# A change to a kernel

A Trainium2 kernel in Tile. Each change is traced through the code before it is run; then its result is given, and at the end why.

## The inputs

From the reference program:

~~~python
D_MODEL = 1024
BATCH = 1
SEQ = 1024
DEPTH = 2
N_A = DEPTH // 2
N_B = DEPTH - N_A
EXPAND = 2
A_WIDTH = EXPAND * D_MODEL
POOL_WINDOWS = (2, 4, 8, 16)
N_POOL_GROUPS = len(POOL_WINDOWS)
GROUP_WIDTH = A_WIDTH // N_POOL_GROUPS
HEAD_DIM = 64
N_HEADS = D_MODEL // HEAD_DIM
N_KV_HEADS = max(1, N_HEADS // 8)
GQA_GROUPS = N_HEADS // N_KV_HEADS
B_WIDTH = N_HEADS * HEAD_DIM
WINDOW = 128
BLOCK = 128
N_BUCKETS = 32
MAX_DISTANCE = 128
EPS = 1e-6
NEG_INF = -1e30
kernel_name = "yoco_pool_swa_sink_hybrid"
_drawn_inputs = setup_inputs
def setup_inputs(seed: int = 0) -> dict:
    key = jax.random.key(seed)
    ks = jax.random.split(key, 18)
    D, E, GW = D_MODEL, A_WIDTH, GROUP_WIDTH
    nrm = jax.random.normal
    f32 = jnp.float32
    return {
        "x": nrm(ks[0], (BATCH, SEQ, D), f32),
        "c": nrm(ks[1], (BATCH, D), f32),
        "norm_g": 1.0 + 0.05 * nrm(ks[2], (DEPTH, D), f32),
        "ada_w": 0.5 * D ** -0.5 * nrm(ks[3], (DEPTH, D, 3 * D), f32),
        "ada_b": 0.02 * nrm(ks[4], (DEPTH, 3 * D), f32),
        "a_w_in": D ** -0.5 * nrm(ks[5], (N_A, D, 2 * E), f32),
        "a_w_group": GW ** -0.5 * nrm(ks[6], (N_A, N_POOL_GROUPS, GW, GW), f32),
        "a_scale": 1.0 + 0.1 * nrm(ks[7], (N_A, E), f32),
        "a_w_out": E ** -0.5 * nrm(ks[8], (N_A, E, D), f32),
        "kv_norm_g": 1.0 + 0.05 * nrm(ks[9], (D,), f32),
        "kv_ada_w": 0.5 * D ** -0.5 * nrm(ks[10], (D, 2 * D), f32),
        "kv_ada_b": 0.02 * nrm(ks[11], (2 * D,), f32),
        "w_kv": D ** -0.5 * nrm(ks[12], (D, 2 * N_KV_HEADS * HEAD_DIM), f32),
        "b_w_in": D ** -0.5 * nrm(ks[13], (N_B, D, 2 * B_WIDTH), f32),
        "b_sinks": 0.5 * nrm(ks[14], (N_B, N_HEADS), f32),
        "b_w_out": B_WIDTH ** -0.5 * nrm(ks[15], (N_B, B_WIDTH, D), f32),
        "rel_bias": 0.5 * nrm(ks[16], (N_BUCKETS, N_HEADS), f32),
        "final_g": 1.0 + 0.05 * nrm(ks[17], (D,), f32),
    }
def setup_inputs(seed=0):
    import zlib
    import numpy as np
    out = dict(_drawn_inputs(seed))
    spreads = {}
    factors = {'norm_g': 3.9,
     'ada_b': 3.756,
     'a_scale': 2.896,
     'kv_norm_g': 8.0,
     'kv_ada_b': 8.0,
     'b_sinks': 64.0,
     'rel_bias': 3.267}
    for name, (base, spread) in spreads.items():
        noise = np.random.default_rng([zlib.crc32(name.encode()), seed]).standard_normal(out[name].shape)
        drawn = base * np.exp(spread * noise) if base else spread * noise
        out[name] = __import__('jax').numpy.asarray(drawn.astype(out[name].dtype))
    for name, factor in factors.items():
        out[name] = (out[name] * factor).astype(out[name].dtype)
    return out
~~~

## The kernel

This version passes the check below. Parts that the changes do not touch are left out, as marked.

~~~python
from contextlib import ExitStack
import sys
import numpy as np
from einops import rearrange as _rearrange
import concourse.bacc as _bacc
import concourse.bass as bass
import concourse.tile as _tile
from concourse import mybir
from concourse.bass_utils import run_bass_kernel_spmd as _run
from concourse.masks import make_identity
from concourse._compat import with_exitstack
F32 = mybir.dt.float32
# ... lines 13 to 16 left out
P = 128
D = 1024
T = 1024
H = 512
KT = D // P
WINDOWS = (2, 4, 8, 16)
EPS = 1e-6
NEG = -1e30
PAD = 16
C_ADAB, C_NG, C_KVB, C_KVG, C_ASC, C_FG, C_SINK = 0, 48, 64, 80, 88, 104, 112
NPACK = 128
LAGS = (6.2, 8.0)
GAPS = (6.9, 6.9, 6.6, 6.6, 6.6, 6.6, 6.6, 6.6)
FIRST = 3.2
PREP = (2.6, 4.0, 2.5)
FINISH = (1.0, 0.0)
# ... lines 33 to 41 stand in the diff
def lies(t):
    return t.rearrange("p (b c) -> p b c", b=2)
def apart(t):
    return t.rearrange("p (c b) -> p b c", b=2)
def moving(t):
    return t.rearrange("p (b c) -> p c b", b=2)
def lies_by_block(t):
    return t.rearrange("p (a b c) -> p a b c", b=2, c=P // 2)
def apart_by_block(t):
    return t.rearrange("p (a c b) -> p a b c", b=2, c=P // 2)
def moving_by_block(t):
# ... lines 53 to 62 left out
PE, ACT, DVE, POOL, SP = ENGINES.values()
LAG = {PE: 0.25, ACT: 0.15, DVE: 0.12, POOL: 0.12, SP: 0.0}
class Tile:
    def __init__(self, home, steps, on):
        self.home, self.steps, self.on = home, steps, on
    def cut(self, on, name, *args, **kw):
        return Tile(self.home, (*self.steps, (name, args, kw)), on)
    def __getitem__(self, i):
        first, *rest = i if isinstance(i, tuple) else (i,)
        if self.on.shape[0] == 4 and first != slice(None):
            a, b, _ = first.indices(P)
            first = slice(a // 32, -(-b // 32))
        return self.cut(self.on[(first, *rest)], "__getitem__", i)
    def rearrange(self, how, **kw):
        return self.cut(_rearrange(self.on, how, **kw), "rearrange", how, **kw)
    def bitcast(self, dtype):
        return self.cut(self.on, "bitcast", dtype)
    def unsqueeze(self, i):
        return self.cut(np.expand_dims(self.on, i), "unsqueeze", i)
    def broadcast_to(self, shape):
        return self.cut(self.on, "broadcast_to", shape)
    def real(self):
        t = self.home.real()
        for name, args, kw in self.steps:
            t = getattr(t, name)(*args, **kw)
        return t
    def columns(self):
        return self.on.size // self.on.shape[0]
class Home:
    def __init__(self, pool, shape, dtype, kw):
# ... lines 93 to 95 left out
        self.on = np.arange(rows * int(np.prod(shape[1:]))).reshape(rows, *shape[1:])
        self.ring = pool.rings.setdefault(kw["tag"], []) if "tag" in kw else None
        self.bufs = kw.get("bufs", pool.bufs)
    def real(self):
        if self.tile is None:
            self.tile = self.pool.pool.tile(self.shape, self.dtype, **self.kw)
        return self.tile
    def place(self):
        if self.ring is None or self.placed:
# ... lines 105 to 127 left out
        self.work, self.pool, self.bufs, self.rings = work, pool, bufs, {}
    def tile(self, shape, dtype, **kw):
        home = Home(self, shape, dtype, kw)
        if not self.work.noting:
            home.place()
            home.real()
        return Tile(home, (), home.on)
# ... lines 135 to 147 left out
class Work:
# ... lines 149 to 159 left out
    def add(self, engine, name, frame, f, args, kw):
        self.count += 1
        line, file = frame.f_lineno, frame.f_code.co_filename
        outs = [kw["out"] if "out" in kw else args[0], kw.get("accum_out")]
        tiles = [a for a in (*args, *kw.values()) if isinstance(a, Tile)]
# ... lines 165 to 173 left out
        n.tiles = tiles
# ... lines 175 to 184 left out
def cost(engine, name, out, tiles, op):
    n = out.columns() if isinstance(out, Tile) else 0
    more = "scalar_tensor" in name or len(tiles) > 2 and engine == ACT
# ... lines 188 to 203 left out
def in_list(notes, begin):
# ... lines 205 to 230 left out
    def sooner(n, now):
        late = max(0.0, free[PE] - queue[-1].want) if queue else 0.0
# ... lines 233 to 247 left out
    for _ in notes:
# ... lines 249 to 264 left out
        (queue.pop() if n.engine == PE else waiting[n.engine].remove(n))
# ... lines 266 to 272 left out
        for m in n.next:
            left[m] -= 1
            m.ready = max(m.ready, n.done + (n.lag if m.engine != n.engine else 0.0))
            if not left[m] and m.engine != PE:
                waiting[m.engine].append(m)
    return sorted(notes, key=lambda n: (n.begin, n.at))
@with_exitstack
def trunk(ctx, tc, xT, x_again, c, pack, ada_first, ada_rest, wu0_in, wg0_in, wa, wg, wao, wkv,
# ... lines 281 to 283 left out
    def pool(name, bufs, on=ctx, **kw):
        return Pool(nc, on.enter_context(tc.tile_pool(name=name, bufs=bufs, **kw)), bufs)
# ... lines 286 to 288 left out
    hp = pool("hpool", 8)
    sp = pool("small", 2)
# ... lines 291 to 293 left out
    def bank(tag):
        return pp.tile([P, H], F32, tag=tag, name="ps_" + tag, bufs=BANKS[tag])
# ... lines 296 to 300 left out
    def half(q):
        return slice(q * H, (q + 1) * H)
    pk = cp.tile([P, NPACK], F32, name="pk")
    xt, xk = [], []
    def new_x():
        xt[:] = [xp.tile([P, 2, T], F32, tag="x", name="x", bufs=4) for _ in range(KT // 2)]
        xk[:] = [xt[k // 2][:, k % 2, :] for k in range(KT)]
# ... lines 308 to 332 left out
    def split_w(raw):
        wh = wp.tile([P, 1024], F32R, tag="wh", name="wh")
        nc.scalar.copy(out=wh, in_=raw)
        wl = wp.tile([P, 1024], F32R, tag="wl", name="wl")
        nc.vector.tensor_sub(out=wl, in0=raw, in1=wh.bitcast(F32))
        return wh, wl
    def fetch(*srcs):
        r = []
        for src in srcs:
            r.append(wp.tile([P, 1024], F32, tag="raw", name="raw"))
            nc.sync.dma_start(r[-1], src)
        return r
    def load_w(src):
        return split_w(*fetch(src))
    kept_w, turns = {}, [0]
    def keep(key, hi, lo, queue=nc.sync):
        kept_w[key] = [kp.tile([P, 1024], F32, name="kw") for _ in range(2)]
        for dst, src in zip(kept_w[key], (hi, lo)):
            queue.dma_start(dst, src.bitcast(F32))
# ... lines 352 to 355 left out
    def rstd_stats(sq, n, more=None):
# ... lines 357 to 377 left out
            sqh[q] = sp.tile([P, H], F32, tag="xn", name="sqh", bufs=5)
            nc.scalar.activation(sqh[q], xs, AF.Square)
        else:
            sq_t[n, q] = sp.tile([P, H], F32, tag="xn", name="sq", bufs=5)
            nc.scalar.activation(sq_t[n, q], xs, AF.Square)
    def square_a(n, q, add=None):
        if n:
            (add or nc.vector).tensor_add(out=sqh[q], in0=sqh[q], in1=sq_t.pop((n, q)))
    def square_add(n, q, add=None):
        square_s(n, q)
        square_a(n, q, add)
    def dense_mm(ps, w, off, acts, k, n):
        lh, ll = w[0][:, off + k * P:off + (k + 1) * P], w[1][:, off + k * P:off + (k + 1) * P]
        mm(ps, lh, acts(k, 0), start=k == 0, stop=False)
        mm(ps, lh, acts(k, 1), start=False, stop=False)
        mm(ps, ll, acts(k, 0), start=False, stop=k == n - 1)
    def passes(ps, w, off, acts, n, start=True, stop=True):
        ks = list(range(n)) if isinstance(n, int) else n
        for k in ks:
            lh = w[0][:, off + k * P:off + (k + 1) * P]
            ll = w[1][:, off + k * P:off + (k + 1) * P]
            for s, (lhs, hl) in enumerate(((lh, 0), (lh, 1), (ll, 0))):
                for q, p in ps:
                    mm(p, lhs, acts(k, hl, q), start=start and k == ks[0] and s == 0,
                       stop=stop and k == ks[-1] and s == 2)
    with ExitStack() as sa:
        ap = pool("apool", 1, sa)
        def tmp(n=PAD + T):
            return ap.tile([P, 2 * PAD + T], F32, tag="tmp", name="tmp", bufs=3)[:, :n]
        def unit(name, dtype=F32R, shape=(P, 2, 2, H)):
            return ap.tile(list(shape), dtype, tag="h", name=name, bufs=6)
        slots_at = []
        def slot(name):
            if not slots_at:
                slots_at.append(ap.tile([P, SLOT_FILL], F32, name="fill2"))
            return ap.tile([P, 2, H], F32R, tag="wo", name=name, bufs=4)
        dp = pool("dram", 1, sa, space=bass.MemoryType.DRAM)
        first_t = unit("first", F32, (P, 2, T))
        cact = ap.tile([P, T], F32, name="cact")
        raw0 = wp.tile([P, 1024], F32, tag="raw", name="raw")
        def ada_dot(raw, ca, col, bcol):
            nc.vector.tensor_tensor_reduce(
                out=raw, in0=raw, in1=ca, scale=0.5, scalar=pk[:, bcol:bcol + 1],
                op0=ALU.mult, op1=ALU.add, accum_out=adac[:, col:col + 1])
        rest_cols = ([(16 + i, C_ADAB + 16 + i) for i in range(8)]
                     + [(48 + i, C_KVB + i) for i in range(16)]
                     + [(24 + i, C_ADAB + 24 + i) for i in range(24)])
        rest_at = [0]
        def ada_step():
            if rest_at[0] < len(rest_cols):
                i = rest_at[0]
                raw = tmp()[:, :T]
                nc.sync.dma_start(raw, ada_rest[i])
                ada_dot(raw, cact, *rest_cols[i])
                rest_at[0] += 1
# ... lines 433 to 439 left out
        second_t = ap.tile([P, 2, T], F32, tag="szu", name="second", bufs=1)
# ... lines 441 to 444 left out
        raws, ads = {}, {}
        def fetch_c(ci):
            nc.sync.dma_start(wgr[:, ci, :], wg0_in[ci])
            if ci:
                raws[ci] = (wp.tile([P, 1024], F32, tag="raw", name="raw") if ci == 1
# ... lines 450 to 461 left out
        def split_wg(ci):
            raw, hi, lo = wgr[:, ci, :], *[t[:, ci, :] for t in wgs]
            nc.scalar.copy(out=hi, in_=raw)
            nc.vector.tensor_sub(out=lo, in0=raw, in1=hi.bitcast(F32))
        def split_wu(ci, cols=slice(0, T), high=nc.scalar.copy):
            if len(wus) <= ci:
                wus.append(hp.tile([P, 2, T], F32R, tag="h", name="wu"))
# ... lines 469 to 472 left out
        def join_mm(m, ps, ci, passes=(0, 1, 2)):
# ... lines 474 to 493 left out
        def block(k, q):
            c, i = k // 4, k % 4
            if (q, c) == (1, 0):
                if (k, q) not in blk_k:
                    t = slot("a21")
                    blk_k[k, q] = t[:, 0, :], t[:, 1, :]
            elif (k, q) not in blk_k:
                if (q, c, i // 2) not in blk:
                    blk[q, c, i // 2] = hp.tile([P, 2, 2, H], F32R, tag="h", name="ha")
                t = blk[q, c, i // 2]
                blk_k[k, q] = t[:, i % 2, 0, :], t[:, i % 2, 1, :]
            return blk_k[k, q]
# ... lines 506 to 509 left out
        def first_h(k, q):
            a, b, h, _ = first_parts(k, q)
# ... lines 512 to 514 left out
        def first_l(k, q):
            _, b, h, l = first_parts(k, q)
# ... lines 517 to 519 left out
        def first_mm(k, q, passes=(0, 1, 2)):
# ... lines 521 to 523 left out
            order = [(s, i) for s in passes for i in range(4)]
            if (k, q) == (KT - 1, 1):
                order.sort(key=lambda e: e[1])
            for s, i in order:
                w, hl = ((0, 0), (1, 0), (0, 1))[s]
# ... lines 529 to 580 left out
        nc.scalar.activation(ctanh, cact, AF.Tanh, scale=0.5)
# ... lines 582 to 625 left out
        nc.scalar.copy(out=rbs[0], in_=bc)
# ... lines 627 to 639 left out
        nc.scalar.copy(out=rbs[1], in_=bc)
# ... lines 641 to 646 left out
        late = [0]
# ... lines 648 to 667 left out
        def next_bank():
            i = ring[0]
            ring[0] += 1
            return bank(("d", "tp", "d", "o", "d", "S", "d", "S")[i % 8])
# ... lines 672 to 702 left out
        def pool_split(g, ct, u):
            cur = pooled(g, u)
            p = pts[ct] = xp.tile([P, 2, T], F32R, tag="x", name="p", bufs=4)
            hi, lo = p[:, 0, :], p[:, 1, :]
            nc.scalar.copy(out=hi, in_=cur)
            nc.vector.tensor_sub(out=lo, in0=cur, in1=hi.bitcast(F32))
        sums_t = [[], [], [], []]
        def sum_part(i, j, hl):
            return sums_t[i][j // 2][:, j % 2, hl, :]
        def block_sums(j):
            if j % 2 == 0:
                for i in range(4):
                    sums_t[i].append(hp.tile([P, 2, 2, H], F32R, tag="h", name="hs") if i == 0
                                     else unit("hs"))
# ... lines 717 to 720 left out
            add, sub = ALU.add, ALU.subtract
            parts = ((0, f22, f21, bs, f22, add, add), (2, f21, f11, None, f21, None, sub),
                     (1, f11, f22, b1, f11, sub, sub), (3, f12, f12, b2, f11, add, sub))
            for i, s, a, shift, b, op0, op1 in parts:
                if shift is None:
# ... lines 726 to 729 left out
                nc.scalar.copy(out=sum_part(i, j, 0), in_=s)
            for i, s, *_ in parts:
                nc.vector.tensor_sub(out=sum_part(i, j, 1), in0=s,
                                     in1=sum_part(i, j, 0).bitcast(F32))
        def weight_parts(raws):
            ws = [None] * 7
            def new(i):
                t = (wp.tile([P, 2, H], F32R, tag=("wh", "wl")[i in (1, 5)], name="ws")
                     if i in (0, 1, 4, 5) else slot("ws"))
                ws[i] = t
            for i in (0, 1, 2, 6, 3, 4, 5):
                new(i)
            full = lambda: sp.tile([P, H], F32, tag="xn", name="tw", bufs=5)
            b11, b21 = raws[0][:, half(0)], raws[0][:, half(1)]
            b12, b22 = raws[1][:, half(0)], raws[1][:, half(1)]
            def split(i, src):
                nc.scalar.copy(out=ws[i][:, 0, :], in_=src)
                nc.vector.tensor_sub(out=ws[i][:, 1, :], in0=src, in1=ws[i][:, 0, :].bitcast(F32))
# ... lines 748 to 752 left out
            yield ws
# ... lines 754 to 756 left out
            yield ws
# ... lines 758 to 760 left out
            yield ws
            split(4, diff(b22, b12))
            split(5, b22)
            split(6, t4)
            yield ws
        def weight_blocks(raws):
            return list(weight_parts(raws))[-1]
        def product(ps, w, acts, start):
            for k in range(4):
                lh, ll = w[:, 0, k * P:(k + 1) * P], w[:, 1, k * P:(k + 1) * P]
# ... lines 771 to 779 stand in the diff
                return ps
            a, e = next_bank(), next_bank()
            product(a, ws[0], b_acts(0, 0), True)
            b = seed(a)
            product(e, ws[1], s_acts(0), True)
            p5 = sp.tile([P, H], F32, tag="xn", name="p5", bufs=5)
            nc.scalar.copy(out=p5, in_=e)
            product(a, ws[2], s_acts(1), False)
            c = seed(a)
            product(b, ws[3], b_acts(0, 1), False)
            evac(0, 0, b, None)
            product(a, ws[4], s_acts(2), False)
            d = seed(a)
            evac(1, 1, a, p5)
            product(c, ws[5], s_acts(3), False)
            evac(1, 0, c, p5)
            product(d, ws[6], b_acts(1, 1), False)
            evac(0, 1, d, None)
        def take_u(u, q, ps, more):
            dst = u[:, PAD + q * H:PAD + (q + 1) * H]
            if more is None:
                nc.scalar.copy(out=dst, in_=ps)
            else:
                nc.vector.tensor_add(out=dst, in0=ps, in1=more)
        def take_z(sz, q, ps, more):
            if more is not None:
                nc.vector.tensor_add(out=ps, in0=ps, in1=more)
            to, ps = lies(sz[:, half(q)]), apart(ps)
            nc.scalar.activation(to, ps, AF.Tanh, scale=0.5)
            nc.vector.scalar_tensor_tensor(out=to, in0=to, scalar=1.0, in1=ps,
                                           op0=ALU.add, op1=ALU.mult)
        def residual(n, q, ps, col):
            xs = xk[n][:, half(q)]
            if q == 0:
# ... lines 814 to 820 stand in the diff
            gf = tmp()[:, :T] if ys[1] is None else ys[1]
            for q in range(2):
                nc.vector.scalar_tensor_tensor(
# ... lines 824 to 832 stand in the diff
        def take_first(i):
            u = first_u[i] = tmp(2 * PAD + T)
            for q in range(2):
                cs = slice(q * H // 2, (q + 1) * H // 2)
                nc.scalar.copy(out=lies(u)[:, :, cs], in_=apart(psu[i, q]))
            nc.scalar.copy(out=u[:, PAD + H - 1:PAD + H], in_=psu[i, 0][:, 0:1])
        def pool_first(i):
            u, p = first_u.pop(i), tmp()[:, :T]
            to = p.rearrange("p (q b c) -> p q b c", q=2, b=2)
            parts = lambda a: u[:, a:a + H].rearrange("p (q c) -> p q c", q=2)
            even, odd, ahead = [parts(a) for a in (0, PAD + H, PAD + H - 1)]
            nc.vector.tensor_sub(out=to[:, :, 0, :], in0=ahead, in1=even)
            nc.vector.tensor_sub(out=to[:, :, 1, :], in0=even, in1=odd)
            nc.sync.dma_start(kept_y[i], p)
        gate_tiles = [None]
        def gate_first(d):
            y = tmp()[:, :T]
            nc.sync.dma_start(y, kept_y[d])
            gated(d, ([y[:, half(q)] for q in range(2)], y), gate_tiles[0][:, d % 2, :])
        def z_first(d, ps):
            for q in range(2):
                take_z(gate_tiles[0][:, d, :], q, ps[q], None)
# ... lines 855 to 860 stand in the diff
        for g in range(1, 4):
# ... lines 862 to 867 stand in the diff
        pool_first(0)
        take_first(1)
        pool_first(1)
        ps0 = gemm_full(w, 0, z_acts, KT)
        w = load_w(wa[17])
        block_sums(1)
        block_sums(2)
        take_first(2)
        pool_first(2)
        take_first(3)
        ps1 = gemm_full(w, 0, z_acts, KT)
        made = weight_parts(fetch(wa[18], wa[19]))
        next(made)
        block_sums(3)
        next(made)
        gate_tiles[0] = sz_tile()
        z_first(0, ps0)
        pool_first(3)
        next(made)
        z_first(1, ps1)
        w_first = next(made)
# ... lines 889 to 922 stand in the diff
            if kind == "U":
                parts = []
                pair_products(w, lambda *args: parts.append(args))
                for t in (1, 0):
                    u = shifted()
                    for tt, q, ps, more in parts:
# ... lines 929 to 1033 stand in the diff
                self.xn = {}
            def fold_h(self, k, f):
                if k % 2 == 0:
                    self.tiles.append(hp.tile([P, 2, 2, H], F32R, tag="h", name="hm"))
                a, b, h = self.args(k)
                self.xn[k] = f
                nc.vector.scalar_tensor_tensor(out=f, in0=xk[k][:, half(self.q)], scalar=a,
                                               in1=self.rb, op0=ALU.mult, op1=ALU.mult)
                nc.scalar.activation(h, f, AF.Identity, bias=b, scale=1.0)
            def fold_l(self, k):
                _, b, h = self.args(k)
                nc.vector.scalar_tensor_tensor(
                    out=self.tiles[k // 2][:, k % 2, 1, :], in0=self.xn.pop(k),
                    scalar=b, in1=h.bitcast(F32), op0=ALU.add, op1=ALU.subtract)
            def args(self, k):
                a, b = self.a0 + k, self.shift + k
                return acol[:, a:a + 1], adac[:, b:b + 1], self.tiles[k // 2][:, k % 2, 0, :]
            def __call__(self, k, i, q=0):
                return moving(self.tiles[k // 2][:, k % 2, i, :])
        rb = slot("rb")[:, 0, :].bitcast(F32)
        hk0 = Modulated(0, rb, 8, 48)
        h10 = Modulated(0, rb, 16, 24)
        got = {}
        plan = []
        def at(t, f, *args, due=12.0):
            plan.append((t, len(plan), f, args, due))
        def put(k, f, *args):
            got[k] = f(*args)
        def step_h(m, k):
            if k % 2 == 0:
                got["xn"] = tmp()
            m.fold_h(k, got["xn"][:, half(k % 2)])
# ... lines 1066 to 1094 stand in the diff
        def late_load(i):
            got["late", i] = tmp()[:, :T]
            nc.sync.dma_start(got["late", i], ada_rest[rest_at[0] + i])
        def late_dot(i):
            ada_dot(got.pop(("late", i)), cact, *rest_cols[rest_at[0] + i])
        row = kp.tile([KT, P], F32, name="row")
        n_late = len(rest_cols) - rest_at[0]
        for i in range(n_late):
            at(-0.6, late_load, i)
            at(4.2 + 1.35 * i, late_dot, i)
        at(9.0, lambda: nc.scalar.dma_start(row.rearrange("n p -> p n"), adac[:, 40:48]))
        at(NT - 0.01, lambda: put("st", rstd_stats, sqh[0], 4))
        at(2 * NT - 0.01, lambda: nc.scalar.copy(out=rb, in_=rstd_spread(got["st"], 4)))
        for i in range(16):
            m = (hk0, h10)[i // 8]
            t = 2 * NT + STEP[0] + STEP[1] * i
            at(t, step_h, m, i % 8, due=0.65 * (i % 8) - 0.5)
            at(t + STEP[2], m.fold_l, i % 8, due=0.65 * (i % 8) - 0.3)
        for j, w in enumerate(("wk", "wv")):
            for k in range(KT):
                def kv_mm(j, k, w):
                    if k == 0:
                        got["ps" + w] = bank("d")
                    dense_mm(got["ps" + w], got[w], 0, hk0, k, KT)
                at(NT * nl + NT * 2 * j + NT / 4 * k, kv_mm, j, k, w)
        for _, _, f, args, nc.due in sorted(plan, key=lambda e: e[:2]):
            f(*args)
# ... lines 1122 to 1129 left out
    class Buf:
        def __init__(self, make, ring=None, turns=0):
            self.make, self.tile, self.touched, self.parts = make, None, [], {}
            self.old = self.before = None
            if ring is not None:
                self.old = ring[-turns] if len(ring) >= turns else None
                self.before = ring[-1] if ring else None
                ring.append(self)
        def __call__(self):
            if self.tile is None:
# ... lines 1140 to 1144 left out
    def ring_of(name, *tiles):
        rings[name] = [there(t) for t in tiles]
    def tile_of(name, pool, shape, dtype, bufs):
        return Buf(lambda: pool.tile(shape, dtype, tag=name, name=name, bufs=bufs),
                   rings.setdefault(name, []), bufs)
    large = [Buf(lambda t=t: t) for t in (*hk0.tiles, *h10.tiles)]
    first_tiles, large = large[4:], large[:4]
    def large_tile(shape, name):
        t = Buf(lambda: hp.tile(shape, F32R, tag="h", name=name))
        t.old = large.pop(0)
# ... lines 1155 to 1164 left out
        for buf, _ in (*reads, *writes):
            touched.setdefault(buf, buf.touched)
            buf.touched.append(n)
        for buf, part in reads:
# ... lines 1169 to 1171 left out
        for buf, part in writes:
# ... lines 1173 to 1177 left out
    def in_order():
# ... lines 1179 to 1205 left out
        for _ in notes:
            best = None
            for e, some in waiting.items():
                if e == PE:
                    some = queue[-1:] if queue and not left[queue[-1]] else []
                if some:
                    begin = max(free[e], min(n.ready for n in some))
                    n = min((n for n in some if n.ready <= begin),
                            key=lambda n: (n.want, number[n]))
# ... lines 1215 to 1218 left out
            (queue.pop() if n.engine == PE else waiting[n.engine].remove(n))
            free[n.engine] = begin + n.length
            for m in n.next:
# ... lines 1222 to 1227 left out
                if not left[m] and m.engine != PE:
                    waiting[m.engine].append(m)
        return sorted(notes, key=lambda n: (n.begin, number[n]))
# ... lines 1231 to 1236 left out
    X = [there(x) for x in xk]
# ... lines 1238 to 1244 left out
    def dense_step(ps, w, off, acts, k, n, cols):
        ks = slice(off + k * P, off + (k + 1) * P)
# ... lines 1247 to 1255 left out
        ps = bank_of("d")
# ... lines 1257 to 1260 left out
    def keys(q, hk, ps=None):
# ... lines 1262 to 1282 left out
    def values(q, hk, ps=None):
# ... lines 1284 to 1345 left out
    def two_rows(b, kv):
        t = twos[b, kv] = tile_of("vd", bp, [P, 2, 2, 64], F32R, 4)
        def part(x, to):
            of, blk = slice(64 * x, 64 * x + 64), b - x
            note(SP, 0.35, lambda: nc.sync.dma_start(
                t()[to:to + 64, x].bitcast(F32), VS[of, 2 * blk + kv].bitcast(F32)),
                [(VSb, (blk // 4, 0)), (VSb, (blk // 4, 1))], [(t, (x, to))], 2.2)
# ... lines 1353 to 1355 left out
    def attend(q, r, b):
# ... lines 1357 to 1362 left out
        pt = tile_of("P", bp, [P, 4, P + 8], F32, 2)
# ... lines 1364 to 1367 left out
        ks = slice((b - 1) * P if b else 0, (b + 1) * P)
        k_on = [(t, (h, x)) for t in (KHb[kv], KLb[kv]) for h in range(2)
                for x in sorted({max(b - 1, 0) // 4, b // 4})]
        def scores(j):
            bk = bank_of("S")
            s = lambda: bk().rearrange("p (e c) -> p e c", e=2)
            lo = 0 if b else P
# ... lines 1375 to 1412 left out
        def turn():
            to = tp().rearrange("p (h i c) -> p i h c", h=2, i=4)
# ... lines 1415 to 1479 left out
        of = tile_of("of", bp, [P, 2 * P], F32, 1)
        def add(e):
# ... lines 1482 to 1512 left out
    def note_square(n, q):
        xs = xk[n][:, half(q)]
        sq = tile_of("xn", sp, [P, H], F32, 5) if n else tile_of("rb1", bp, [P, H], F32, 1)
# ... lines 1516 to 1518 left out
        else:
            to = squares_in[q]
# ... lines 1521 to 1525 left out
            def tile(i, n):
                def done(ps):
                    note(DVE, 0.72, lambda: residual(n, q, ps(), 40), [(ps, 0)], x_on(n, q))
                    if part == 1:
                        note_square(n, q)
                return gemm_steps(w, i * 512, acts, 4, done)
# ... lines 1532 to 1541 left out
    def out_most(n2):
        def run(w):
            acts = heads(1, 1, range(3))
            def tile(i, n):
                xs = xk[n][:, H:T - LAST]
                on = [(X[n], 1)]
                def done(ps):
                    note(DVE, 0.6, lambda: nc.vector.scalar_tensor_tensor(
                        out=xs, in0=ps()[:, :H - LAST], scalar=adac[:, 40 + n:41 + n], in1=xs,
                        op0=ALU.mult, op1=ALU.add), [(ps, 0)], on)
                    if n == 0:
                        sqq[0] = tile_of("raw", wp, [P, 1024], F32R, 2)
                    t = sqq[0]
                    sq = lambda x: t().bitcast(F32)[:, x * H:x * H + H - LAST]
                    x = 1 if n else 0
                    note(ACT, 0.5, lambda: nc.scalar.activation(sq(x), xs, AF.Square),
                         on, [(t, x)])
                    if n:
                        note(DVE, 0.6, lambda: nc.vector.tensor_add(
                            out=sq(0), in0=sq(0), in1=sq(1)), [(t, 1)], [(t, 0)])
                    note(ACT, 0.5, lambda: nc.scalar.activation(
                        xs, xs, AF.Copy, scale=pk[:, C_FG + n:C_FG + n + 1]), (), on)
                return gemm_steps(last_w[n2], i * 512, acts, 4, done, H - LAST)
# ... lines 1565 to 1590 left out
    def out_end(n2, ks):
        def run(w):
# ... lines 1593 to 1596 left out
            qs = heads(1, 1, (3,))
# ... lines 1598 to 1613 left out
        ps = end[n2]
# ... lines 1615 to 1666 left out
    def fetch_any(key):
        if key in kept_w:
# ... lines 1669 to 1677 left out
        raw = tile_of("raw1", bp, [P, 1024], F32, 2)
        src = (wb if key[0] == "b" else wbo)[key[1:]]
        note(SP, 0.35, lambda: nc.sync.dma_start(raw(), src), (), [(raw, 0)], 3.6)
        return key, raw, None
    def split_any(key, raw, w):
# ... lines 1683 to 1696 left out
        if not stays:
            kept_w[key] = [kp.tile([P, 1024], F32, name="kw") for _ in range(2)]
# ... lines 1699 to 1705 left out
    def note_stats(sq, n, more=None):
# ... lines 1707 to 1732 left out
    def finish(t0, n, gap):
        ts = slice(t0, t0 + n * P)
        x_of = lambda k: x_on(k, 0) if t0 == 0 else [(X[k], 1)]
        def gen():
            bc = note_spread(n)
            if gap:
                bank_row, bc = bc, tile_of("xn", sp, [P, H], F32, 5)
                note(ACT, 0.55, lambda: nc.scalar.copy(
                    out=bc()[:, :n * P], in_=bank_row()[:, :n * P]), [(bank_row, 0)], [(bc, 0)])
            def tile(k, on=()):
                xs = xk[k][:, ts]
                if n == 4:
                    note(DVE, 0.8, lambda: nc.vector.scalar_tensor_tensor(
                        out=xs, in0=xs, scalar=pk[:, C_FG + k:C_FG + k + 1], in1=bc(),
                        op0=ALU.mult, op1=ALU.mult), [(bc, 0)], x_of(k), 5.0)
                elif k == KT - 1:
                    rb = tile_of("xn", sp, [P, H], F32, 5)
                    note(ACT, 0.55, lambda: nc.scalar.copy(
                        out=rb()[:, :n * P], in_=bc()[:, :n * P]), [(bc, 0), *on], [(rb, 0)])
                    note(POOL, 0.9, lambda: nc.gpsimd.tensor_mul(
                        out=xs, in0=xs, in1=rb()[:, :n * P]), [(rb, 0)], x_of(k))
                else:
                    note(DVE, 0.5, lambda: nc.vector.tensor_mul(
                        out=xs, in0=xs, in1=bc()[:, :n * P]), [(bc, 0), *on], x_of(k))
            def store(k):
                on, by = (POOL, nc.gpsimd) if n == 4 else (SP, nc.sync)
# ... lines 1759 to 1811 left out
        events.sort(key=lambda e: e[:2])
    def advance():
        t, _, gen = events.pop(0)
# ... lines 1815 to 1870 left out
    asked = [fetch_any(specs[i][0]) for i in srcs[1:2]]
# ... lines 1872 to 1877 left out
    for i, (src, run) in enumerate(specs):
# ... lines 1879 to 1908 left out
        cols(f(final_g)), np.repeat(f(b_sinks).reshape(1, 16), P, axis=0)], axis=1))
# ... lines 1910 to 1920 left out
        ada_rest=ct(np.concatenate([at0[2], kvt, at1], axis=0)),
# ... lines 1922 to 1925 left out
        wao=ct(w_o.reshape(2, 8, P, 8, P).transpose(3, 0, 2, 1, 4)).reshape(8, 2, P, 1024),
        wkv=ct(ntile(f(w_kv))).reshape(2, P, 1024),
        wb=ct(ntile(f(b_w_in)[0])).reshape(16, P, 1024),
# ... lines 1929 to 1948 left out
~~~

## The check

Each version is built for the chip and then run in the instruction-level simulator with its race detector on. The run must end, and the outputs must be finite and agree with the reference within bounds. A version can fail by a data race, a semaphore race, a deadlock, NaN or inf, wrong values, a read of memory that it has not written, or a refusal by the build. The simulator fills memory that was never written with NaN and refuses most reads of bytes that still belong to an earlier tile. Tile gives a tile its slot at its first write; tiles of one tag take their slots in the order in which the code first writes them, while other ready work may be reordered; a deadlock over slots is found when the kernel is built. The race detector takes semaphore waits and drains, with what follows from them, as order. Queue order serves between TensorE's matmuls and transposes, except in the row-tile case below; on another engine it does not order a compute instruction's write after an earlier compute instruction's read, whatever the distance. It also counts as data races, when nothing orders them, two engines on one PSUM bank and 32-partition quadrant, reads included; two matmuls from different row tiles of one tiling mode into one bank and quadrant; and two Pool instructions in which different Q7 cores both read or both write the same 16 partitions, the cores being counted from each operand's start partition. A wait on an engine's compute instruction covers its earlier compute instructions. Most reads of SBUF or PSUM bytes last written under another tensor's name are refused, padding included.

## Change 1, to the kernel above

~~~diff
--- before.py
+++ after.py
@@ -33,9 +33,8 @@
 AFTER = (0.1, 0.8, 1.4)
 STEP = (1.0, 1.75, 2.1)
 LATE = 5
-ADA = (0, 0, 3, 6, 7, 6)
-BESIDE = 6
-JOBS = ("S", "SA", "SA", "SA", "SA", "", "SA", "", "SA", "")
+ADA = (1, 2, 2, 2)
+JOBS = ('SAS', 'SAS', 'SA', 'SA', 'SA', 'A', '', '')
 LAST = P
 CONST_FILL = 44
 SLOT_FILL = 32
@@ -771,9 +770,10 @@
                 for s, (lhs, hl) in enumerate(((lh, 0), (lh, 1), (ll, 0))):
                     mm(ps, lhs, acts(k, hl), start=start and k == 0 and s == 0,
                        stop=k == 3 and s == 2, skip_group_check=True)
-        def pair_products(ws, evac):
-            b_acts = lambda q, c: lambda k, hl: moving(block(4 * c + k, q)[hl])
-            s_acts = lambda i: lambda k, hl: moving(sum_part(i, k, hl))
+        def pair_products(ws, evac, b_part=None, s_part=None):
+            b_part, s_part = b_part or (lambda k, q, hl: block(k, q)[hl]), s_part or sum_part
+            b_acts = lambda q, c: lambda k, hl: moving(b_part(4 * c + k, q, hl))
+            s_acts = lambda i: lambda k, hl: moving(s_part(i, k, hl))
             def seed(src):
                 ps = next_bank()
                 nc.scalar.copy(out=ps, in_=src)
@@ -814,7 +814,7 @@
                 xs, ps = lies(xs), apart(ps)
             nc.vector.scalar_tensor_tensor(out=xs, in0=ps, scalar=adac[:, col + n:col + n + 1],
                                            in1=xs, op0=ALU.mult, op1=ALU.add)
-        kept_g = [dp.tile([P, T], F32, name=f"kept_g{i}") for i in range(14)]
+        kept_g = [dp.tile([P, T], F32, name=f"kept_g{i}") for i in range(16)]
         kept_y = [dp.tile([P, T], F32, name=f"kept_y{i}") for i in range(4)]
         z_acts = lambda k, hl, q: moving(block(k, q)[hl])
         def gated(i, ys, sz):
@@ -824,9 +824,7 @@
                     out=lies(gf[:, half(q)]), in0=(apart if ys[1] is None else lies)(ys[0][q]),
                     scalar=asch[:, i:i + 1], in1=lies(sz[:, half(q)]),
                     op0=ALU.mult, op1=ALU.mult)
-            if i < 14:
-                nc.sync.dma_start(kept_g[i], gf)
-            return gf
+            nc.sync.dma_start(kept_g[i], gf)
         def sz_tile():
             return ap.tile([P, 2, T], F32, tag="szu", name="sz", bufs=1)
         first_u = {}
@@ -855,6 +853,10 @@
         def pair_w(kind, g, j):
             if kind == "Y":
                 return load_w(wg[g, j])
+            if kind == "H":
+                return load_w(wao[j, 1])
+            if kind == "O":
+                return weight_blocks(fetch(wao[j, 0], wao[4 + j, 0]))
             t = (16 if kind == "Z" else 0) + 4 * g + 2 * j
             return weight_blocks(fetch(wa[t], wa[t + 1]))
         steps = [("Z", 0, 1), ("U", 1, 0), ("U", 1, 1)]
@@ -862,6 +864,7 @@
             if g > 1:
                 steps += [("U", g, 0), ("U", g, 1)]
             steps += [("Z", g, 0), ("Y", g, 0), ("Z", g, 1), ("Y", g, 1)]
+        steps += [("O", 0, m) for m in range(4)] + [("H", 0, n) for n in range(KT)]
         w = split_w(*first_raw)
         block_sums(0)
         take_first(0)
@@ -889,34 +892,93 @@
         gate_first(0)
         gate_first(1)
         g_parts, g_units = {}, {}
-        def split_g(k, raws):
-            if k % 2 == 0:
-                g_units[0] = hp.tile([P, 2, 2, H], F32R, tag="h", name="gh")
-                if k < 12:
-                    g_units[1] = unit("gh")
-                elif k == 12:
-                    g_units[1] = ap.tile([P, 2, 2, H], F32R, tag="szu", name="gh", bufs=1)
-            for q in range(2):
-                t = slot("gh") if q == 1 and k >= 14 else g_units[q][:, k % 2]
-                g_parts[k, q] = t[:, 0, :], t[:, 1, :]
-                raw, hi, lo = raws[q], t[:, 0, :], t[:, 1, :]
-                nc.scalar.copy(out=hi, in_=raw)
-                nc.vector.tensor_sub(out=lo, in0=raw, in1=hi.bitcast(F32))
-        def gather(*ks):
-            for k in ks:
-                if k % 2 or k in (4, 6):
-                    raws = [sp.tile([P, H], F32, tag="xn", name="gr", bufs=5) for _ in range(2)]
-                    for q in range(2):
-                        nc.sync.dma_start(raws[q], kept_g[k][:, half(q)])
-                else:
-                    raw = tmp()[:, :T]
-                    nc.sync.dma_start(raw, kept_g[k])
-                    raws = [raw[:, half(q)] for q in range(2)]
-                split_g(k, raws)
+        def bring(k, q, tiles, j):
+            t = g_parts[k, q] = tiles[:, j % 2]
+            nc.sync.dma_start(t[:, 1, :].bitcast(F32), kept_g[k][:, half(q)])
+        def part(t):
+            lo = t[:, 1, :]
+            nc.scalar.copy(out=t[:, 0, :], in_=lo.bitcast(F32))
+            nc.vector.tensor_sub(out=lo, in0=lo.bitcast(F32), in1=t[:, 0, :].bitcast(F32))
+        g_sums = {}
+        kept_s = [[dp.tile([P, T], F32, name=f"kept_s{j}{i}") for i in range(2)]
+                  for j in range(4)]
+        def sum_up(j):
+            raws = [tmp()[:, :T] for _ in range(2)]
+            for raw, k in zip(raws, (j, 4 + j)):
+                nc.sync.dma_start(raw, kept_g[k])
+            s1, s2, s3, s0 = [raw[:, half(q)] for raw in raws for q in range(2)]
+            for out, a, b, op in ((s0, s0, s2, ALU.add), (s2, s2, s1, ALU.subtract),
+                                  (s1, s0, s1, ALU.subtract), (s3, s3, s1, ALU.subtract)):
+                nc.vector.tensor_tensor(out=out, in0=a, in1=b, op=op)
+            for to, raw in zip(kept_s[j], raws):
+                nc.sync.dma_start(to, raw)
+        def first_half():
+            for of, q, hall, on in ((0, 0, hp, g_parts), ((1, 1), 0, hp, g_sums),
+                                    ((0, 0), 1, None, g_sums), (4, 0, hp, g_parts),
+                                    ((0, 1), 2, None, g_sums), ((1, 0), 3, None, g_sums),
+                                    (4, 1, hp, g_parts)):
+                for j in range(4):
+                    if j % 2 == 0:
+                        tiles = (unit("gs") if hall is None else
+                                 hp.tile([P, 2, 2, H], F32R, tag="h", name="gb"))
+                    t = tiles[:, j % 2]
+                    if on is g_parts:
+                        on[of + j, q] = t
+                        src = kept_g[of + j][:, half(q)]
+                    else:
+                        on[q, j] = t
+                        src = kept_s[j][of[0]][:, half(of[1])]
+                    nc.sync.dma_start(t[:, 1, :].bitcast(F32), src)
+                    part(t)
+        def second_half():
+            for k in range(8, 16):
+                if k % 2 == 0:
+                    g_units.update({0: hp.tile([P, 2, 2, H], F32R, tag="h", name="gh"),
+                                    1: unit("gh")})
+                for q in range(2):
+                    bring(k, q, g_units[q], k)
+                    part(g_parts[k, q])
         def again_x(*ks):
             for k in ks:
                 for q in range(2):
                     nc.sync.dma_start(xk[k][:, half(q)], x_again[k * P:(k + 1) * P, half(q)])
+        ws, outs = {}, {}
+        staged = [1, 8, 9, 2, 3, 10, 11]
+        def ask():
+            if not jobs:
+                return
+            raw = tmp()[:, :1024]
+            kind = jobs.pop(0)
+            if kind == "A":
+                i = rest_at[0]
+                nc.sync.dma_start(raw, ada_rest[i])
+                rest_at[0] += 1
+                asked.append(lambda: ada_dot(raw, cact, *rest_cols[i]))
+            else:
+                i = staged.pop(0)
+                nc.sync.dma_start(raw, wb[i])
+                asked.append(lambda: stage_split(i, raw))
+        def stage_split(i, raw):
+            hi = stage_hi[i % 2].rearrange("p a c -> p (a c)")
+            nc.scalar.copy(out=hi, in_=raw)
+            lo = raw.bitcast(F32R)
+            nc.vector.tensor_sub(out=lo, in0=raw, in1=hi.bitcast(F32))
+            keep(("b", i), hi, lo)
+        def g_acts(k, hl, q):
+            return moving(g_parts[8 + k, q][:, hl, :])
+        def out_first(n, q, ps, more):
+            if more is not None:
+                nc.vector.tensor_add(out=ps, in0=ps, in1=more)
+            residual(n, q, ps, 16)
+        def out_second(n):
+            qs = (0, 1) if n < LATE else (0,)
+            got = [next_bank() for _ in qs]
+            passes([(q, got[q]) for q in qs], ws[n], 0, g_acts, KT)
+            for q in qs:
+                residual(n, q, got[q], 16)
+            for q in qs:
+                square_add(n, q)
+        jobs, asked = list("".join(JOBS)), []
         nxt = w_first
         for i, (kind, g, j) in enumerate(steps):
             w, nxt = nxt, pair_w(*steps[i + 1]) if i + 1 < len(steps) else None
@@ -929,105 +991,57 @@
                         if tt == t:
                             take_u(u, q, ps, more)
                     pool_split(g, 2 * j + t, u)
+                for _ in range(((0, 0), (0, 0), (3, 3), (0, 0))[g][j]):
+                    ada_step()
             elif kind == "Z":
                 gate_tiles[0] = sz = sz_tile()
                 pair_products(w, lambda t, q, ps, more: take_z(sz[:, t, :], q, ps, more))
                 for d in ((2, 3) if g == 0 else ()):
                     gate_first(d)
-                for _ in range(5 * j if 0 < g < 3 else 0):
+                for _ in range(((0, 0), (4, 5), (2, 4), (0, 0))[g][j]):
                     ada_step()
+                for i in (((), ()), ((), ()), ((0,), (1,)), ((2, 3), ()))[g][j]:
+                    sum_up(i)
                 if (g, j) == (3, 1):
-                    gather(0, 1, 2, 3)
+                    first_half()
+            elif kind == "O":
+                if j == 0:
+                    new_x()
+                again_x(j, 4 + j)
+                pair_products(w, lambda t, *args, j=j: out_first(j + 4 * t, *args),
+                              lambda k, q, hl: g_parts[k, q][:, hl, :],
+                              lambda i, k, hl: g_sums[i, k][:, hl, :])
+                for _ in range(ADA[j]):
+                    ada_step()
+                if j == 3:
+                    second_half()
+            elif kind == "H":
+                if j == 0:
+                    stage_hi = [slot("stage") for _ in range(2)]
+                    for _ in range(2):
+                        ask()
+                ws[j] = w
+                out_second(j)
+                for _ in JOBS[j]:
+                    asked.pop(0)()
+                    ask()
             else:
                 for t in range(2):
                     ps = gemm_full(w, t * 512, lambda k, hl, q: moving(pts[k][:, hl, :])[:, q * H // 2:(q + 1) * H // 2],
                                    [0, 1, 3, 2])
-                    gf = gated(4 * g + 2 * j + t, (ps, None), gate_tiles[0][:, t, :])
-                    if (g, j) == (3, 1):
-                        split_g(14 + t, [gf[:, half(q)] for q in range(2)])
-                for _ in range(2 if g < 3 else 0):
+                    gated(4 * g + 2 * j + t, (ps, None), gate_tiles[0][:, t, :])
+                for _ in range(((0, 0), (2, 2), (2, 2), (3, 0))[g][j]):
                     ada_step()
-        def half_w(n, hf):
-            return load_w(wao[n, hf])
-        def g_acts(hf):
-            return lambda k, hl, q: moving(g_parts[8 * hf + k, q][hl])
-        order = ([(0, 0), (1, 0), (0, 1), (1, 1)]
-                 + [(n, hf) for n in range(2, KT) for hf in range(2)])
-        ws, outs = {}, {}
-        staged = [1, 8, 9, 2, 3, 10, 11]
-        def ask():
-            if not jobs:
-                return
-            raw = tmp()[:, :1024]
-            kind = jobs.pop(0)
-            if kind == "A":
-                i = rest_at[0]
-                nc.gpsimd.dma_start(raw, ada_rest[i])
-                rest_at[0] += 1
-                asked.append(lambda: ada_dot(raw, cact, *rest_cols[i]))
-            else:
-                i = staged.pop(0)
-                nc.gpsimd.dma_start(raw, wb[i])
-                asked.append(lambda: stage_split(i, raw))
-        def stage_split(i, raw):
-            hi = stage_hi[i % 2].rearrange("p a c -> p (a c)")
-            nc.scalar.copy(out=hi, in_=raw)
-            lo = raw.bitcast(F32R)
-            nc.vector.tensor_sub(out=lo, in0=raw, in1=hi.bitcast(F32))
-            keep(("b", i), hi, lo, nc.gpsimd)
-        ws[0, 0] = half_w(0, 0)
-        gather(4, 5, 6, 7)
-        def out_half(i):
-            n, hf = order[i]
-            qs = (0, 1) if n < LATE else (0,)
-            if hf == 0:
-                outs[n] = [next_bank() for _ in qs]
-            passes([(q, outs[n][q]) for q in qs], ws[n, hf], 0, g_acts(hf), KT,
-                   hf == 0, hf == 1)
-            if hf == 1:
-                for q in qs:
-                    residual(n, q, outs[n][q], 16)
-                for q in qs:
-                    square_add(n, q)
-        raw = fetch(wao[order[1]])
-        for i in range(BESIDE):
-            ws[order[i + 1]] = split_w(*raw)
-            raw = fetch(wao[order[i + 2]])
-            if i == 0:
-                gather(8, 9)
-                new_x()
-                again_x(0)
-                gather(10, 11, 12, 13)
-            else:
-                again_x(i)
-            for _ in range(ADA[i]):
-                ada_step()
-            out_half(i)
-        stage_hi = [slot("stage") for _ in range(2)]
-        jobs, asked = list("".join(JOBS)), []
-        for _ in range(3):
-            ask()
-        for i in range(BESIDE, len(order)):
-            if i + 1 < len(order):
-                ws[order[i + 1]] = split_w(*raw)
-            if i + 2 < len(order):
-                raw = fetch(wao[order[i + 2]])
-            if i < KT:
-                again_x(i)
-            for _ in JOBS[i - BESIDE]:
-                asked.pop(0)()
-                ask()
-            out_half(i)
         assert not staged
         mod_scale(8, 56, C_KVG)
         mod_scale(16, 32, C_NG + 8)
         late = list(range(LATE, KT))[::-1]
         def last_chunk(i):
-            n, c = late[i // 4], i % 4
+            n, c = late[i // 2], i % 2
             if c == 0:
-                got[n] = bank(("S", "d")[i // 4 % 2])
-            passes([(1, got[n])], ws[n, c // 2], (c % 2) * 512,
-                   lambda k, hl, q: moving(g_parts[4 * c + k, q][hl]), 4, c == 0, c == 3)
+                got[n] = bank(("S", "d")[i // 2 % 2])
+            passes([(1, got[n])], ws[n], c * 512,
+                   lambda k, hl, q: g_acts(4 * c + k, hl, q), 4, c == 0, c == 1)
         class Modulated:
             def __init__(self, q, rb, a0, shift):
                 self.q, self.rb, self.a0, self.shift, self.tiles = q, rb, a0, shift, []
@@ -1066,29 +1080,29 @@
         def get_raw(key, src):
             lraw[key] = fetch(src)[0]
         def take_h(key):
-            w = (ws if isinstance(key, tuple) else got)[key] = [
+            w = (ws if isinstance(key, int) else got)[key] = [
                 wp.tile([P, 1024], F32R, tag=t, name=t) for t in ("wh", "wl")]
             nc.scalar.copy(out=w[0], in_=lraw[key])
         def take_l(key):
-            w = (ws if isinstance(key, tuple) else got)[key]
+            w = (ws if isinstance(key, int) else got)[key]
             nc.vector.tensor_sub(out=w[1], in0=lraw.pop(key), in1=w[0].bitcast(F32))
             if key in again:
                 keep(again[key], *w)
         lraw = {}
         again = {"wk": ("kv", 0), "wv": ("kv", 1), "wq": ("b", 0)}
         NT = 12 * 0.2157
-        nl = 4 * len(late)
-        weights = ([((n, hf), wao[n, hf]) for n in late[1:] for hf in range(2)]
+        nl = 2 * len(late)
+        weights = ([(n, wao[n, 1]) for n in late[1:]]
                    + [("wk", wkv[0]), ("wv", wkv[1]), ("wq", wb[0])])
         for i, (key, src) in enumerate(weights):
-            t = NT * 2 * (i + 1)
+            t = NT * 2 * i
             at(t - 4 * NT + 1.31 if i > 1 else -1.0, get_raw, key, src)
             at(t + 0.05, take_h, key, due=-0.2)
             at(t + 1.3, take_l, key, due=0.2)
         for i in range(nl):
             at(NT * i, last_chunk, i)
-            if i % 4 == 3:
-                t, n = NT * (i + 1), late[i // 4]
+            if i % 2 == 1:
+                t, n = NT * (i + 1), late[i // 2]
                 at(t + AFTER[0], lambda n: residual(n, 1, got[n], 16), n, due=3.0)
                 at(t + AFTER[1], square_s, n, 1, due=3.0)
                 at(t + AFTER[2], square_a, n, 1, due=3.0)
~~~

### Trace

1. The diff, in order.
   - Constants: `ADA` becomes 4 entries, `JOBS` 8, and `BESIDE` goes.
   - `pair_products` gets `b_part` and `s_part`.
   - `kept_g` grows to 16 DRAM tiles, and `gated` always stores and returns nothing.
   - `pair_w` gets kinds "O" (`weight_blocks` of two `wao[.,0]` tiles) and "H" (`wao[j,1]`). `steps` gets 4 O and 8 H.
   - `gather` and `split_g` go. `bring`, `part`, `sum_up`, `first_half` and `second_half` come in, with DRAM `kept_s`, tag "h" in two pools, and tag "tmp".
   - The loop gets O and H branches and new `ada_step` counts. The old half-by-half loop goes, and staging DMAs move from gpsimd to sync.
   - Late chunks go from 4 to 2 per n, and `ws` keys become ints.

2. `pair_products` itself. With a = `b_acts(0,0)`, the activations are A[q,c], with A11=(0,0), A12=(0,1), A21=(1,0), A22=(1,1). Weights are b11, b21 from `raws[0]` and b12, b22 from `raws[1]`. For "O", `raws[0]` is `wao[j,0]` and `raws[1]` is `wao[4+j,0]`, so t picks output tile j+4t. This agrees with `out_first(j + 4 * t, *args)`. The defaults keep the old callers' behaviour.

3. The scheme, by its four outputs: a = A11·b11, then `ws[2]` with sum 1, then `ws[4]` with sum 2. The copy taken before sum 2 goes on with `ws[5]` and sum 3, and p5 is `ws[1]` with sum 0. `split(4, diff(b22, b12))` and `split(5, b22)` are printed. This is Winograd's form. The (1,1) output is a + p5 = A11b11 + S2T2 + (sum 2)(ws4) + S1T1. It needs sum 0 = A21+A22, sum 1 = sum 0 − A11, sum 3 = A12 − sum 1, and sum 2 = A11−A21 with ws4 = b22−b12.

4. The same sums in the kept `block_sums` tuples, whose fields are i, s, a, shift, b, op0, op1.
   - i=0: f21 + bs + f22.
   - i=1: f22 − b1 − f11, where f22 already holds sum 0.
   - i=3: f12 + b2 − f11, where f11 already holds sum 1.
   - In each of these a is the left operand and b the right.
   - i=2 is `(2, f21, f11, None, f21, None, sub)`, so f11 − f21. Its issuing line is left out, but a on the left is how the sibling rows read, and it agrees with step 3.

5. `sum_up(j)` in the change. `raws` come from `kept_g[j]` (c=0) and `kept_g[4+j]` (c=1). The unpacking `s1, s2, s3, s0` runs over raw, then q: s1=(q0,c0)=A11, s2=(q1,c0)=A21, s3=(q0,c1)=A12, s0=(q1,c1)=A22.
   - `(s0, s0, s2, ALU.add)`: A22+A21, which is sum 0.
   - `(s2, s2, s1, ALU.subtract)`: out=s2, in0=s2, in1=s1, so A21 − A11.
   - `(s1, s0, s1, ALU.subtract)`: sum 0 − A11, which is sum 1.
   - `(s3, s3, s1, ALU.subtract)`: A12 − sum 1, which is sum 3.

   The second has the opposite sign to what step 3 needs. Could the order of the loop undo it? s1 is still A11 at that moment, and s2 is not written again.

6. Could `first_half` swap it back? The map is: `((1,1),0)` is `kept_s[j][1]` half 1 = s0 to sum 0; `((0,0),1)` = s1 to sum 1; `((0,1),2)` = s2 to sum 2; `((1,0),3)` = s3 to sum 3. `part(t)` only splits into high and low parts. The matmuls only add. No negation exists on this path.

7. Could the weights differ for kind "O"? They come from `weight_blocks`, the same function as for "Z" and "U", so ws4 has one sign for both. The body of `diff` is not printed. For both uses to be right, the kept sum 2 and the new one would have to share a sign, and by steps 4 and 5 they do not. The wrong term enters a before `d = seed(a)`, so it reaches (1,1) and (0,1): all tokens of q=1 for all 8 output tiles. The error is −2·(A11−A21)(b22−b12), which is not small.

8. Hp slots (8). `first_half` takes 2 tiles each for parts 0-3 q0, sum 0, parts 4-7 q0 and parts 4-7 q1, so 8. Units (6): three sums times 2 = 6. Both are emitted after the products of Z(3,1), the last reader of `block` and `sums_t`. `second_half` takes 4 and 4 after the products of O 3, so the releases come from earlier code.

9. Reads of DRAM. `kept_g[0..7]` are stored by `gated`, the last at Y(1,1). `sum_up` runs at Z(2,0), Z(2,1) and twice at Z(3,0), so each source is written earlier. `kept_s` is stored before `first_half`. `second_half` reads 8..15, the last stored at Y(3,1). Tile tracks these dependencies and supplies the semaphores.

10. Counts of jobs. The `JOBS` string holds 7 S and 6 A, 13 in all. H 0 primes 2, and the pops are 3+3+2+2+2+1 = 13, so `asked.pop(0)` never runs dry and `assert not staged` holds. Two raws stay outstanding against 3 "tmp" bufs, and two stage tiles use "wo" slots after the last O weights.

11. `ada_step` counts: U gives 6, Z 15, Y 11, O 7 and jobs 6, so 45 of 48, against 46 before (10+8+22+6). Late dots, without any elided ones, run at 4.2, 5.55 and 6.9, ahead of the row DMA at 9.0. Columns 16..23, which the residual in O needs, are the first 8 of `rest_cols`.

12. Late outputs. `late` = [7, 6, 5] and `ws[7]` stays from H. 6 and 5 are reloaded from `wao[n,1]`. Chunks c=0,1 cover k 0..7 of the second half through `g_acts`, and `nl` = 6. The first-half q=1 contribution for these n came in at O, so nothing is dropped.

13. Legality. `tensor_tensor` on fp32 SBUF halves shares partitions 0-127 and writes one operand in place, elementwise. `part` lets VectorE write the float32r low part last, and `bring`'s DMA writes the same bytes under the same tile first. Moving staging DMAs to sync changes the issuer and with it the queue, not the bytes moved.

14. Weighing. Slots, counts, sources and order close on printed lines. The sign of sum 2 in `(s2, s2, s1, ALU.subtract)` is not undone anywhere, is certain on every schedule, and yields finite numbers. The remaining doubt is the unprinted `diff` and the issue line for i=2, which would have to reverse their operands. The forecast is wrong values in the second token half of the first residual, carried to the output.

Verdict before the run: it gives wrong values (chance of passing: 8 in 100).

### Result

The version read memory that it had not written, or went out of bounds.

~~~text
RuntimeError: Attempt to read data for sbuf tensor hm_4792 (id: 590) accessed memory that's potentially conflicting with
  - gb_3506 (line 100, id: 444)
~~~

## Trying a fix

The message refuses a read of `hm_4792` over bytes last owned by `gb_3506`, a `first_half` tile; line 100 is printed with the latter. This `hm` tile belongs to `Modulated`. `nl` fell from 12 to 6, so with NT = 2.588 the "wk" product of k = 7 is noted at 6·NT + 1.75·NT = 20.06. Its `fold_l` stands at 2·NT + 1 + 7·1.75 + 2.1 = 20.53. The sorted plan therefore reads the low part before its only write; k = 6 passes, 18.78 before 19.41. The set-off is `nl = 2 * len(late)`. A repair must note that write first. Lowering `STEP[2]` moves only the low folds. "wv" runs later. Separately, the reversed sum 2 of steps 5 to 7 still stands and is mended too.

~~~diff
--- before.py
+++ after.py
@@ -32,5 +32,5 @@
 FINISH = (1.0, 0.0)
 AFTER = (0.1, 0.8, 1.4)
-STEP = (1.0, 1.75, 2.1)
+STEP = (1.0, 1.75, 1.5)
 LATE = 5
 ADA = (1, 2, 2, 2)
@@ -908,5 +908,5 @@
                 nc.sync.dma_start(raw, kept_g[k])
             s1, s2, s3, s0 = [raw[:, half(q)] for raw in raws for q in range(2)]
-            for out, a, b, op in ((s0, s0, s2, ALU.add), (s2, s2, s1, ALU.subtract),
+            for out, a, b, op in ((s0, s0, s2, ALU.add), (s2, s1, s2, ALU.subtract),
                                   (s1, s0, s1, ALU.subtract), (s3, s3, s1, ALU.subtract)):
                 nc.vector.tensor_tensor(out=out, in0=a, in1=b, op=op)
~~~

The last low fold moves to 19.93, before its reader at 20.06, and every earlier k keeps a wider margin. Each `fold_l` still follows its `step_h` by 1.5, and the order of "tmp" allocations stays. Sum 2 becomes A11 − A21 while s1 still holds A11. No tile or byte is added. The remaining risk is a left-out use of `STEP`, an unprinted operand order in `diff`, or a later fault that the refused read hid. Chance of passing: 77 in 100.

The patched version passed the check.

The run confirms that the two hunks together clear the refused read and give values within bounds; neither was tested alone, and the patched version was not run on a chip. The patch cures the fault: each low fold is noted before its reader, so the matmul of k = 7 now waits for the write that it needs, and nothing else is made to wait by hand. It gives up 0.6 of planned distance between high and low folds; the margin at k = 7 is 0.13. The start in `at(NT * nl + NT * 2 * j + NT / 4 * k, kv_mm, j, k, w)` is another place for a repair; it was not tried.

## Why change 1 failed

The rule is the check's: most reads of SBUF or PSUM bytes last written under another tensor's name are refused. Before the change `nl` was 12, so K's k = 7 stood at 35.59, after the same fold. On a chip nothing makes a matmul wait for a write noted later, so it would read leftover bytes (not run). Second rule: sum 2 must be A11 − A21, as `block_sums` forms it for the same `ws[4]`.

The trace in hindsight. Step 12 stopped too early. It recorded "`nl` = 6" and checked only that no chunk of the residual was dropped. It treated `nl` as a count of `last_chunk` calls, but `at(NT * nl + NT * 2 * j + NT / 4 * k, kv_mm, j, k, w)` also uses it as the start time of the K and V matmuls. No step compared that time with `at(t + STEP[2], m.fold_l, ...)`, although both lines are printed with every constant.

Step 8 counted `hp` slots for the `gb` and `gh` tiles but did not go on to the `hm` tiles that follow them in the ring.

The sign fault of steps 5 to 7 is borne out by the code, and the patched version has `(s2, s1, s2, ALU.subtract)`. No run compared the values with the old sign, since the failing run was refused first. The forecast of step 14, wrong values, was not what the check reported, and its statement that order closes on printed lines was false, since the planned order of the K product and the low fold does not.

To carry over. When a change alters a count that also sets planned times, as `nl` does here, recompute the last write and the matching read for every index whose code order follows those times.
